# A change to a kernel

A Trainium2 kernel in raw Bass. Each change is traced through the code before it is run; then its result is given, and at the end why.

## The inputs

From the reference program:

~~~python
D_MODEL = 1024
BATCH = 1
SEQ = 1024
DEPTH = 1
DEC_BATCH = 8
DEC_SEQ = 8
PAST_LEN = 1024
PAGE_SIZE = 128
HEAD_DIM = 64
RWKV_HEADS = 4
RWKV_W = RWKV_HEADS * HEAD_DIM
W_LORA = 32
A_LORA = 32
G_LORA = 64
RWKV_PROJ = 3 * RWKV_W + W_LORA + A_LORA + G_LORA
GN_EPS = 64e-5
GMLP_GROUPS = 4
GMLP_W = GMLP_GROUPS * HEAD_DIM
CHUNK = 128
LN_EPS = 1e-5
SB_HEADS = 8
SB_W = SB_HEADS * HEAD_DIM
Q_BLOCK = 128
SB_BIAS_INIT = -6.0
D_MIX = RWKV_W + GMLP_W + SB_W
P_TOTAL = RWKV_PROJ + 2 * GMLP_W + 3 * SB_W
N_GROUPS = 4
EXPERTS_PER_GROUP = 4
N_EXPERTS = N_GROUPS * EXPERTS_PER_GROUP
TOP_K = 2
D_EXPERT = 256
N_MOD = 6
RMS_EPS = 1e-6
kernel_name = "hymba_rwkv7_gmlp_stickbreak_hmoe_step"
~~~

The reference program's inputs, by name, type and shape:

~~~text
x_prompt: float32 [1, 1024, 1024]
x_sample: float32 [8, 8, 1024]
cache_k: float32 [1, 80, 128, 8, 64]
cache_v: float32 [1, 80, 128, 8, 64]
page_table: int32 [8, 8]
state_rwkv: float32 [1, 8, 4, 64, 64]
state_rwkv_shift: float32 [1, 8, 896]
c_prompt: float32 [1, 1024]
c_sample: float32 [8, 1024]
norm1_g: float32 [1, 1024]
norm2_g: float32 [1, 1024]
w_mod: float32 [1, 1024, 6144]
b_mod: float32 [1, 6144]
w_in: float32 [1, 1024, 2944]
rwkv_mu: float32 [1, 896]
rwkv_w0: float32 [1, 256]
rwkv_w_up: float32 [1, 32, 256]
rwkv_a0: float32 [1, 256]
rwkv_a_up: float32 [1, 32, 256]
rwkv_g_up: float32 [1, 64, 256]
rwkv_k_k: float32 [1, 256]
rwkv_k_a: float32 [1, 256]
rwkv_r_k: float32 [1, 4, 64]
rwkv_ln_g: float32 [1, 256]
rwkv_ln_b: float32 [1, 256]
gmlp_ln_g: float32 [1, 256]
gmlp_ln_b: float32 [1, 256]
gmlp_ws: float32 [1, 4, 128, 128]
gmlp_bs: float32 [1, 4, 128]
sb_bias: float32 [1, 8]
w_out: float32 [1, 1024, 1024]
router_g_w: float32 [1, 1024, 4]
router_g_b: float32 [1, 4]
router_e_w: float32 [1, 1024, 16]
router_e_b: float32 [1, 16]
exp_wg: float32 [1, 16, 1024, 256]
exp_wu: float32 [1, 16, 1024, 256]
exp_wd: float32 [1, 16, 256, 1024]
final_g: float32 [1024]
~~~

## The kernel

This version passes the check below. Parts that the changes do not touch are left out, as marked.

~~~python
from contextlib import ExitStack
import numpy as np
import concourse.bass as bass
from concourse import mybir
F32 = mybir.dt.float32
I32 = mybir.dt.int32
U32 = mybir.dt.uint32
ALU = mybir.AluOpType
ACT = mybir.ActivationFunctionType
AXX = mybir.AxisListType.X
P = 128
D = 1024
KT = D // P
SEQ, SB, ST = 1024, 8, 8
NS = SB * ST
TOK = SEQ + NS
NT = SEQ // P
COLS = ((0, 512), (512, 1024), (1024, TOK))
HD = 64
# ... lines 20 to 22 left out
GW, GG = 256, 4
SBW, SH = 512, 8
OG = RPROJ
OQ = OG + 2 * GW
PAGE, NPAGE = 128, 8
# ... lines 28 to 33 stand in the diff
DECAY = float(np.exp(-0.5))
def each(eng, n, body, unroll=2):
    full = n // unroll
    if full > 1:
        with eng.Fori(0, full) as i:
# ... lines 39 to 45 left out
def ahead(eng, n, front, back, lead=1, back_first=False):
# ... lines 47 to 49 left out
    def both(t, u, r):
        if back_first:
            back(t, u, r)
        front(t + lead, (u + lead) % 2, r + (u + lead) // 2)
        if not back_first:
            back(t, u, r)
# ... lines 56 to 60 left out
def wait_apart(eng, sem, value, passed):
    eng.wait_ge(sem, value)
    eng.sem_inc(passed, 1)
class Phase:
    passed = []
# ... lines 66 to 70 left out
    def __exit__(self, *_):
        self.passed.extend(self.semaphores)
# ... lines 73 to 76 left out
    def clear_passed(self):
        if self.passed:
            self.nc.clear_and_free_semaphores(list(self.passed))
            self.passed.clear()
    def sb(self, name, shape, dt=F32):
        return self.ctx.enter_context(self.nc.sbuf_tensor(f"{self.name}_{name}", shape, dt))
    def ps(self, name, shape, dt=F32):
        return self.ctx.enter_context(self.nc.psum_tensor(f"{self.name}_{name}", shape, dt))
    def sem(self, name):
        self.semaphores.append(self.nc.alloc_semaphore(name=f"{self.name}_{name}"))
        return self.semaphores[-1]
def bc(ap, axis, n):
    return ap.unsqueeze(axis).to_broadcast([*ap.shape[:axis], n, *ap.shape[axis:]])
def constants(nc, ph, keep):
    ident, head_ones, neg_from, neg_ones = (keep[k] for k in ("ident", "head_ones", "neg_from", "neg_ones"))
    built = ph.sem("const_built")
    def build(pool):
        def fill(ap, value):
            nc.gpsimd.memset(ap, value).then_inc(built, 1)
        for at, half in enumerate((0, HD)):
            fill(head_ones[half:half + HD, half:half + HD], 1.0)
            pool.wait_ge(built, 2 * at + 1)
            fill(head_ones[half:half + HD, HD - half:P - half], 0.0)
            pool.wait_ge(built, 2 * at + 2)
# ... lines 101 to 104 left out
        pool.wait_ge(built, 8)
        nc.gpsimd.affine_select(out=ident[:, :], in_=ident[:, :], compare_op=ALU.not_equal, fill=1.0,
                                base=0, pattern=[[-1, P]], channel_multiplier=1).then_inc(built, 1)
        nc.gpsimd.affine_select(out=neg_from[:, :], in_=neg_from[:, :], compare_op=ALU.is_ge, fill=0.0,
                                base=0, pattern=[[-1, P]], channel_multiplier=1).then_inc(built, 1)
        pool.wait_ge(built, 10)
# ... lines 111 to 121 left out
def front(nc, T, keep):
    hT, v_sb, v_g, R, c_T, ident = (keep[x_] for x_ in ("hT", "v_sb", "v_g", "R", "c_T", "ident"))
    MR, RING, QUADS = SB + 1, 4, P // MOD_M
# ... lines 125 to 129 left out
    with Phase(nc, "fr") as ph:
# ... lines 131 to 137 left out
        rows = ph.sb("sums", [P, MOD_COLS])
# ... lines 139 to 142 left out
        build, built = constants(nc, ph, keep)
        names = ("c_loaded bias_loaded silu_done c_turned cT_zeroed cT_ready sq_done ms_done rt_done rstd_done scaled turned "
                 "h_kept mod_step rows_kept mod_turned mod_ready h_by_dve h_by_act s_scaled s_ready v_done vg_kept vs_kept")
        s = {x_: ph.sem(x_) for x_ in names.split()}
        x_loaded = [ph.sem(f"x_loaded{n}") for n in range(NT + 1)]
        w_loaded = [ph.sem(f"w_loaded{u}") for u in range(RING)]
        wv_loaded = ph.sem("wv_loaded")
# ... lines 150 to 153 left out
        with ph.block() as block:
# ... lines 155 to 178 left out
            def _(pool):
                build(pool)
                h_s = hT[:, :, SEQ:TOK].rearrange("p k (b t) -> p k b t", b=SB)
                pool.wait_ge(s["h_kept"], NT + 1)
                pool.wait_ge(s["mod_ready"], 2)
                for k in range(KT):
                    last = nc.gpsimd.tensor_tensor(h_s[:, k, :, :], h_s[:, k, :, :], bc(gain_T[:, k, 0:SB], 2, ST), ALU.mult)
                last.then_inc(s["s_scaled"], 1)
                pool.wait_ge(s["s_scaled"], 1)
                for k in range(KT):
                    last = nc.gpsimd.tensor_tensor(h_s[:, k, :, :], h_s[:, k, :, :], bc(shift_T[:, k, 0:SB], 2, ST), ALU.add)
                last.then_inc(s["s_ready"], 1)
# ... lines 191 to 219 left out
            def _(pe):
                pe.wait_ge(built, 10)
# ... lines 222 to 224 left out
                nc.tensor.transpose(ps_c[:, KT, 0:KT], g_rows[:, :], ident[0:KT, 0:KT]).then_inc(s["c_turned"], 1)
# ... lines 226 to 322 left out
def chunk_masks(nc, pool, keep, built):
    masks, own, I2, ident = (keep[x_] for x_ in ("masks", "own", "I2", "ident"))
    count = [0]
    def step(ins):
        count[0] += 1
        ins.then_inc(built, 1)
        pool.wait_ge(built, count[0])
    def select(ap, op, base, pattern, mult):
        step(nc.gpsimd.affine_select(out=ap, in_=ap, compare_op=op, fill=0.0, base=base, pattern=pattern,
                                     channel_multiplier=mult))
    for h in range(2):
        rows = slice(h * HD, h * HD + HD)
# ... lines 335 to 340 left out
        for ap, pattern in ((masks["s"][rows, :, :], [[0, 3], [-ST, SB], [0, ST]]), (own[rows, :], [[-ST, SB]])):
# ... lines 342 to 345 left out
def rwkv_project(nc, T, keep, mod_rows):
    hT, R, B, ends, gates = (keep[x_] for x_ in ("hT", "R", "B", "ends", "rwkv_g"))
    mT, c_T, head_ones, ident, last_rows = (keep[x_] for x_ in ("mT", "c_T", "head_ones", "ident", "last_rows"))
# ... lines 349 to 358 left out
    for at in ((6, 1), (6, 2)):
        mods_at.pop(at)
    for at in ((3, 2), (4, 2), (5, 2)):
# ... lines 362 to 369 left out
    with Phase(nc, "rp") as ph:
# ... lines 371 to 400 left out
        with ph.block() as block:
# ... lines 402 to 454 left out
            def _(pool):
                chunk_masks(nc, pool, keep, s["masks_built"])
# ... lines 457 to 632 left out
            def _(dve):
                V = nc.vector
                count = [0]
                def step(ins):
                    count[0] += 1
                    ins.then_inc(s["did"], 1)
                    dve.wait_ge(s["did"], count[0])
# ... lines 640 to 728 left out
def rwkv_chunks(nc, T, keep):
    gates = keep["rwkv_g"]
    R, B, mT, ends = keep["R"], keep["B"], keep["mT"], keep["ends"]
# ... lines 732 to 735 left out
    L_, N_ = 0, 1
# ... lines 737 to 742 left out
    with Phase(nc, "rc") as ph:
        RING = 3
# ... lines 745 to 752 left out
        S, S_sum = ph.sb("S", [P, 2, 2, C]), ph.sb("S_sum", [P, 2, C])
# ... lines 754 to 773 left out
        with ph.block() as block:
# ... lines 775 to 798 left out
            def _(pe):
# ... lines 800 to 857 left out
                def square(n, k):
                    L, N = pw[:, (k - 1) % RING, L_, :, :], pw[:, (k - 1) % RING, N_, :, :]
# ... lines 860 to 1101 left out
                    def step(i, ins):
                        ins.then_inc(g["normed"], 1)
                        dve.wait_ge(g["normed"], STEPS_OF_NORM * n + i)
# ... lines 1105 to 1223 left out
def gated_mlp(nc, T, keep):
    hT, mT, v_g, ident = keep["hT"], keep["mT"], keep["v_g"], keep["ident"]
    G = GG * NT
    parts = [(slice(0, P), slice(0, NT), G, 0), (slice(0, NS), slice(NT, NT + 1), GG, 1)]
    with Phase(nc, "gm") as ph:
# ... lines 1229 to 1242 left out
        def groups(t, part, size=None):
            rows, tiles, n, _ = part
            return t[rows, tiles, :].rearrange("p t (g c) -> p (t g) c", c=HD)
        with ph.block() as block:
# ... lines 1247 to 1266 left out
            def _(pool):
                nc.gpsimd.memset(ws_s[:, :, :], 0.0).then_inc(zeroed, 1)
                pool.wait_ge(loaded, 16 * (3 + 2 * GG + SB))
                nc.gpsimd.affine_select(out=ws[:, :, :], in_=ws[:, :, :], compare_op=ALU.is_ge, fill=0.0, base=0,
                                        pattern=[[0, GG], [-1, P]], channel_multiplier=1).then_inc(masked, 1)
                nc.gpsimd.affine_select(out=ws_s[:, :, :], in_=ws_s[:, :, :], compare_op=ALU.is_ge, fill=0.0, base=0,
                                        pattern=[[0, GG], [-1, NS]], channel_multiplier=1).then_inc(masked, 1)
# ... lines 1274 to 1304 left out
            def _(act):
                for rows, tiles, _, _ in parts:
                    nc.scalar.activation(v_g[rows, tiles, :], v_g[rows, tiles, :], ACT.Gelu_apprx_tanh).then_inc(gelus, 1)
                for i, (rows, _, n, _) in enumerate(parts):
                    act.wait_ge(did, LN_STEPS // 2 * i + 6)
                    nc.scalar.activation(st[2][rows, i, 0:n], st[1][rows, i, 0:n], ACT.Sqrt).then_inc(rooted, 1)
                for f, ps in enumerate((ps_u, ps_u1)):
                    act.wait_ge(u_done, f + 1)
                    nc.scalar.activation(mT[:, 2 + f, :], ps[:, 0:TOK], ACT.Gelu_apprx_tanh).then_inc(u_kept, 1)
                act.wait_ge(turned, 1)
                nc.scalar.activation(wsT[:, :, :].rearrange("p g t -> p (g t)"), ps_s[:, :], ACT.Copy).then_inc(turned_kept, 1)
                nc.scalar.activation(ws_sT[:, :, :].rearrange("p g t -> p (g t)"), ps_u[0:NS, 0:GG * NS],
                                     ACT.Copy).then_inc(turned_kept, 1)
            @block.vector
            def _(dve):
                count = [0]
                def step(ins):
                    count[0] += 1
                    ins.then_inc(did, 1)
                    dve.wait_ge(did, count[0])
                for i, part in enumerate(parts):
                    rows, tiles, n, _ = part
# ... lines 1327 to 1353 left out
def attention(nc, T, keep):
    hT, mT, v_sb, v_new, qs, ks = (keep[x_] for x_ in ("hT", "mT", "v_sb", "v_new", "qs", "ks"))
    ident = keep["ident"]
# ... lines 1357 to 1360 left out
    HALVES = [slice(0, HD), slice(HD, P)]
# ... lines 1362 to 1371 left out
    turned_at, count = {}, 0
# ... lines 1373 to 1381 left out
    with Phase(nc, "at") as ph:
# ... lines 1383 to 1399 left out
        with ph.block() as block:
# ... lines 1401 to 1428 left out
            def _(pool):
                nc.gpsimd.tensor_copy(v_new[:, :], v_sb[0:NS, NT, :])
                def mask(n, h):
                    at = slice(tile_of(n) * P, tile_of(n) * P + P)
                    pool.wait_ge(g["z_read"], 2 * first_chunk[n] + h + 1)
                    for t, fill in ((free[n % 2][:, h, at], 1.0), (A[:, n % 2, h, at], 0.0)):
                        last = nc.gpsimd.affine_select(out=t, in_=t, compare_op=ALU.is_gt, fill=fill, base=0, pattern=[[-1, P]],
                                                       channel_multiplier=1)
                    last.then_inc(g["masked"], 1)
                for n in range(UNITS):
                    for h in range(2):
                        mask(n, h)
# ... lines 1441 to 1620 left out
def sampled_attention(nc, T, keep):
    mT, v_new, qs, ks = keep["mT"], keep["v_new"], keep["qs"], keep["ks"]
    ident = keep["ident"]
# ... lines 1624 to 1629 left out
    with Phase(nc, "sa") as ph:
# ... lines 1631 to 1656 left out
        with ph.block() as block:
            @block.sync
            def _(sp):
                sp.wait_ge(g["bias_zeroed"], 1)
                for h in range(SH):
                    at = h // 2 * GROUP + h % 2 * ST
                    sp.dma_start(bias[at:at + ST, :], T["sb_bias"][:, h:h + 1].to_broadcast([ST, 1])).then_inc(g["bias_loaded"], 16)
                def load_keys(b, half):
                    sp.wait_ge(g["turned"], (b - 2) * NPAGE + (half + 1) * HALF)
                    load_half(sp, T["cache_k"], k[b % 2][:, half * HALF:(half + 1) * HALF, :], table, b, half, k_loaded[b % 2][half])
                for b in range(2, SB):
                    for half in range(2):
                        load_keys(b, half)
                for n in range(EARLY, EARLY + 2):
                    at = PROJECT_ORDER[n] * P
                    sp.dma_start(keep["rp_w"][:, n % 2, :, :], T["w_in"].rearrange("(k p) n -> p k n", p=P)[:, :, at:at + P]).then_inc(keep["rp_w_loaded"][n % 2], 16)
            @block.gpsimd
            def _(pool):
                def load_values(b, half):
                    i = 2 * b + half
                    if i >= V_SLOTS:
                        pool.wait_ge(g["values_done"], i - V_SLOTS + 1)
                    load_half(pool, T["cache_v"], v[i % V_SLOTS], table, b, half, v_loaded[i % V_SLOTS])
                nc.gpsimd.memset(bias[:, :], 0.0).then_inc(g["bias_zeroed"], 1)
                nc.gpsimd.iota(row_i[:, :], pattern=[[0, 1]], base=0, channel_multiplier=1).then_inc(g["counted"], 1)
                nc.gpsimd.iota(step_i[:, :], pattern=[[1, ST]], base=0, channel_multiplier=0).then_inc(g["counted"], 1)
                for b in range(SB):
                    for half in range(2):
                        load_values(b, half)
# ... lines 1686 to 1798 left out
            def _(dve):
                V = nc.vector
                count = [0]
                def step(ins):
                    count[0] += 1
                    ins.then_inc(g["ready"], 1)
                    dve.wait_ge(g["ready"], count[0])
# ... lines 1806 to 1858 left out
                def keep_output(b):
                    dve.wait_ge(g["y_turned"], b + 1)
                    for x_ in range(2):
                        rows, at = slice(x_ * HD, x_ * HD + HD), slice(x_ * ST, (x_ + 1) * ST)
                        V.tensor_tensor(mT[rows, KT - FT:KT, SEQ + b * ST:SEQ + (b + 1) * ST], ps_o[rows, :, at],
                                        y_new[rows, :, b, at], ALU.add).then_inc(g["y_kept"], 1)
# ... lines 1865 to 1879 left out
def out_project(nc, T, keep, mod_rows, h2_rows):
    mT, x1, logits, ident = keep["mT"], keep["x1"], keep["logits"], keep["ident"]
    NL = NGR + NE
    with Phase(nc, "op") as ph:
# ... lines 1884 to 1899 left out
        s = {x_: ph.sem(x_) for x_ in names.split()}
        stored = keep["h2_stored"]
        x_loaded = [ph.sem(f"x_loaded{x_}") for x_ in range(2)]
        with ph.block() as block:
            @block.sync
            def _(sp):
                x_tiles = T["x_prompt"].rearrange("(n p) d -> p n d", p=P)
                load_mod(sp, gate["p"], mod_rows, 2, s["gate_loaded"])
                sp.dma_start(x1[:, 0:2, :], x_tiles[:, 0:2, :]).then_inc(x_loaded[0], 16)
# ... lines 1909 to 1913 left out
                sp.dma_start(x1[:, 2:NT, :], x_tiles[:, 2:NT, :]).then_inc(x_loaded[1], 16)
                sp.dma_start(x1[0:NS, NT, :], T["x_sample"]).then_inc(x_loaded[1], 16)
# ... lines 1916 to 1918 left out
                def store(n, u, r):
                    m = rows_of(n)
                    sp.wait_ge(s["h2_done"], n + 1)
                    sp.dma_start(h2_rows[bass.ds(n * P, m), :], h2[0:m, u, :]).then_inc(stored[u], 16)
                each(sp, NT + 1, store)
            @block.gpsimd
            def _(pool):
                nc.gpsimd.memset(wr[:, :, :], 0.0).then_inc(s["padded"], 1)
                pool.sem_inc(s["product_done"], 2)
                def stage(n, u, r):
                    m = rows_of(n)
                    pool.wait_ge(s["product_done"], n + 1)
                    nc.gpsimd.tensor_copy(m_t[:, u, :, 0:m], mT[:, :, bass.ds(n * P, m)]).then_inc(s["staged"], 1)
# ... lines 1932 to 1939 left out
            def _(pe):
# ... lines 1941 to 1982 left out
                def both(n, u, r, first=False, sampled=False):
                    turn(n, u)
                    if not first:
                        add(n - 1)
                    if sampled:
                        product_sampled(n + 2, u)
                        route(n, u)
                        return
                    product(n + 2, u, 0)
                    route(n, u)
                    product(n + 2, u, 1)
# ... lines 1994 to 2009 left out
            def _(act):
# ... lines 2011 to 2013 left out
                act.sem_inc(s["ht_kept"], 1)
                act.sem_inc(s["groups_kept"], 1)
# ... lines 2016 to 2031 left out
                def both(n, u, r):
                    evacuate(n, u, r)
                    stats(n + 1, (u + 1) % 2, r)
                    keep_groups(n)
# ... lines 2036 to 2046 left out
            def _(dve):
                dve.sem_inc(s["gated_done"], 2)
                for u in range(2):
                    dve.sem_inc(stored[u], 16)
                dve.sem_inc(s["logits_kept"], 1)
                dve.sem_inc(s["routed"], 1)
                nc.vector.memset(logits[:, NT, :], 0.0).then_inc(s["gains"], 1)
# ... lines 2054 to 2064 left out
                def norm(n, u, r):
# ... lines 2066 to 2091 left out
                    dve.wait_ge(stored[u], r * 16 + 16)
# ... lines 2093 to 2096 left out
                def keep_logits(n, u, r):
                    m = rows_of(n)
                    dve.wait_ge(s["routed"], n + 2)
                    nc.vector.tensor_tensor(logits[0:m, bass.ds(n, 1), :].squeeze(1), ps_l[0:m, 0:NL], br[0:m, :],
# ... lines 2101 to 2113 stand in the diff
        eng.wait_ge(keep["routed"], 1)
        return eng.value_load(unit_expert[0:1, EU:EU + 1], min_val=ROUNDS_MIN - 1, max_val=ROUNDS - 1)
    def unit_of(u, r, last):
        return r + last + 1 if u else r
    def rounds(eng, last, first, body):
        with eng.Fori(first, ROUNDS - 1) as r:
            with eng.If(last > r):
                body(r)
    with Phase(nc, "ex") as ph:
        low_first = ph.sb("low_first", [P, EG])
# ... lines 2124 to 2130 stand in the diff
        picks = ph.sb("picks", [P, N, 2, EG])
        tmp = ph.sb("tmp", [P, N, NGR, EG])
        chosen, place = ph.sb("chosen", [P, N * 2, NE]), ph.sb("place", [P, N * 2, NE])
        run, same = ph.sb("run", [P, NE, N * 2 + 1]), ph.sb("same", [P, NE, N * 2 + 1])
        counts = ph.sb("counts", [P, NE, N * 2 + 1])
        tiles, first = ph.sb("tiles", [P, NE]), ph.sb("first", [P, NE])
        cmp1, cmp2, cmp3 = ph.sb("cmp1", [P, NE, MAX_TILES]), ph.sb("cmp2", [P, NE, NE]), ph.sb("cmp3", [P, EU, NE])
        slot_f, expert_f = ph.sb("slot_f", [P, N * 2]), ph.sb("expert_f", [P, EU + 1])
        slot_i, part_i = ph.sb("slot_i", [P, N * 2], I32), ph.sb("part_i", [P, 2, N * 2], I32)
        part_f = ph.sb("part_f", [P, 2, N * 2])
        unit_token, row_hot = ph.sb("unit_token", [P, N * 2, EU]), ph.sb("row_hot", [P, N * 2, UNIT])
        used, cmp4 = ph.sb("used", [P, 1]), ph.sb("cmp4", [P, EU // 2 - 1])
        iota_i, iota_j, iota_r = ph.sb("iota_i", [P, EU], I32), ph.sb("iota_j", [P, MAX_TILES], I32), ph.sb("iota_r", [P, UNIT], I32)
        flat = lambda t, size: t[:, :, :].rearrange("p k t -> p (k t)")[:, 0:size]
# ... lines 2145 to 2154 stand in the diff
        ps_tokens = ps_h[:, :, :].rearrange("p k c -> p (k c)")[:, 0:EU]
# ... lines 2156 to 2162 stand in the diff
            @block.sync
            def _(sp):
                last = last_round(sp)
                def expert_of(unit):
                    return sp.value_load(unit_expert[0:1, bass.ds(unit, 1)], min_val=0, max_val=NE - 1)
# ... lines 2168 to 2176 left out
                def load_w1(u, r):
                    def load_half(e, half, loaded):
                        ks = slice(half * (KT // 2), (half + 1) * (KT // 2))
                        for x_, name in enumerate(("exp_wg", "exp_wu")):
                            sp.dma_start(w1[:, u, x_, ks, :],
                                         T[name][bass.ds(e, 1), :, :].squeeze(0).rearrange("(p k) f -> p k f", k=KT)[:, ks, :]).then_inc(loaded, 16)
                    def load(e):
                        load_half(e, 0, w1_loaded[u])
                        wait_apart(sp, s["gu_done"], r * 2 + u + 1, s["passed"])
                        load_half(e, 1, w1_rest[u])
                    def skip():
                        sp.sem_inc(w1_loaded[u], 32)
                        wait_apart(sp, s["gu_done"], r * 2 + u + 1, s["passed"])
                        sp.sem_inc(w1_rest[u], 32)
                    wait_apart(sp, s["gu_half"], r * 2 + u + 1, s["passed"])
                    unless_held(u, r, load, skip)
                def load_wd(u, r):
# ... lines 2194 to 2196 left out
                    wait_apart(sp, s["down_done"], r * 2 + u + 1, s["passed"])
                    unless_held(u, r, load, lambda: sp.sem_inc(wd_loaded[u], 16))
                def both(r):
                    load_w1(1, r)
                    load_wd(0, r)
                    load_w1(0, r + 1)
                    load_wd(1, r)
                load_w1(0, 0)
                both(0)
                rounds(sp, last, 1, both)
# ... lines 2207 to 2234 stand in the diff
                pool.wait_ge(keep["h2_stored"][0], 16 + 16 * (NT // 2 + 1))
                pool.wait_ge(keep["h2_stored"][1], 16 + 16 * (NT // 2))
                pool.wait_ge(s["tokens_kept"], 1)
                def gather(r):
                    wait_apart(pool, s["turned"], r + 1, s["x_free"])
                    for u, rows in enumerate(HALVES):
                        nc.gpsimd.tensor_copy(here[rows, :], token[rows, bass.ds(unit_of(u, r, last), 1)]).then_inc(s["here"], 1)
# ... lines 2242 to 2258 stand in the diff
                pe.wait_ge(did, HOT)
                for n in range(N):
                    for c in range(2):
# ... lines 2262 to 2267 left out
                pe.sem_inc(s["turned"], 1)
                pe.sem_inc(s["gu_half"], 2)
                pe.sem_inc(s["gu_done"], 2)
                pe.sem_inc(s["down_done"], 2)
                def turn(r):
                    pe.wait_ge(s["gathered"], r * 16 + 16)
                    wait_apart(pe, s["x_kept"], r + 1, s["turn_passed"])
# ... lines 2275 to 2297 left out
                def down(i, u, r):
                    pe.wait_ge(wd_loaded[u], r * 16 + 16)
                    pe.wait_ge(s["hid_kept"], i + 2)
                    pe.wait_ge(s["y_kept"], i + 1)
                    for k in range(FK):
                        for x_, rows in enumerate(HALVES):
                            final = nc.tensor.matmul(ps_y[rows, u, :], hid_T[:, k, :], wd[:, u, k, x_ * (D // 2):(x_ + 1) * (D // 2)],
                                                    start=(k == 0), stop=(k == FK - 1))
                    final.then_inc(s["down_done"], 1)
                turn(0)
                gate_up(0, 0, 0)
                gate_up(1, 1, 0)
                pe.wait_ge(s["tokens_kept"], 1)
                turn_hidden(0, 0)
                def both(r):
                    turn(r + 1)
                    for u in range(2):
                        i = r * 2 + u
                        down(i, u, r)
                        turn_hidden(i + 1, (u + 1) % 2)
                        gate_up(i + 2, u, r + 1)
# ... lines 2319 to 2323 left out
            def _(act):
                for i, (t, after) in enumerate(((gl, 6), (el, 16))):
                    act.wait_ge(did, after)
                    nc.scalar.activation(t[:, :, :], t[:, :, :], ACT.Exp).then_inc(exped, 1)
# ... lines 2328 to 2358 stand in the diff
                def step(ins):
                    count[0] += 1
                    ins.then_inc(did, 1)
                    dve.wait_ge(did, count[0])
# ... lines 2363 to 2394 left out
                assert count[0] == PICKED, count[0]
                step(V.tensor_tensor(two[:, :], gates[:, :, 0], gates[:, :, 1], ALU.add))
# ... lines 2397 to 2407 stand in the diff
                step(V.tensor_tensor_scan(backward(run), backward(same), backward(counts), 0.0, ALU.mult, ALU.add))
                step(V.tensor_tensor(cmp1[:, :, :], bc(run[:, :, 0], 2, MAX_TILES), bc(starts[:, :], 1, NE), ALU.is_gt))
                step(V.tensor_reduce(tiles[:, :], cmp1[:, :, :], axis=AXX, op=ALU.add))
                step(V.tensor_tensor(cmp2[:, :, :], bc(tiles[:, :], 1, NE), experts_before[:, :, :], ALU.mult))
                step(V.tensor_reduce(first[:, :], cmp2[:, :, :], axis=AXX, op=ALU.add))
                by_choice = lambda ap: ap.rearrange("p e n -> p n e")
                step(V.tensor_tensor(place[:, :, :], by_choice(run[:, :, 1:]), by_choice(ps_before), ALU.subtract))
                step(V.scalar_tensor_tensor(place[:, :, :], bc(first[:, :], 1, 2 * N), float(UNIT), place[:, :, :], ALU.mult, ALU.add))
# ... lines 2416 to 2431 stand in the diff
                step(V.tensor_scalar(expert_f[:, 0:EU], expert_f[:, 0:EU], -1.0, None, ALU.add))
                step(V.tensor_reduce(used[:, :], tiles[:, :], axis=AXX, op=ALU.add))
                step(V.tensor_tensor(cmp4[:, :], used[:, :].to_broadcast([P, EU // 2 - 1]),
                                     tiles_at[:, :].rearrange("p (t u) -> p t u", u=2)[:, 1:, 0], ALU.is_gt))
                step(V.tensor_reduce(expert_f[:, EU:EU + 1], cmp4[:, :], axis=AXX, op=ALU.add))
                step(V.tensor_copy(unit_expert[:, :], expert_f[:, :]))
                assert count[0] == EXPERT, count[0]
# ... lines 2439 to 2445 stand in the diff
                dve.sem_inc(s["hid_turned"], 2)
                def keep_x(r):
# ... lines 2448 to 2450 left out
                def up(i, u):
                    dve.wait_ge(s["gu_done"], i + 3)
                    dve.wait_ge(s["hid_turned"], i + 1)
                    nc.vector.tensor_copy(hid[UNIT:P, u, :], ps_g[UNIT:P, u, 0:DE]).then_inc(s["upped"], 1)
                def keep_hidden(i):
                    dve.wait_ge(s["hid_turned"], i + 3)
                    dve.wait_ge(s["down_done"], i + 2)
# ... lines 2458 to 2464 stand in the diff
                def both(r):
                    keep_x(r + 1)
                    keep_hidden(r * 2 + 1)
                    up(r * 2 + 2, 0)
                    keep_hidden(r * 2 + 2)
# ... lines 2470 to 2487 stand in the diff
        diag = ph.sb("diag", [P, 4, 2, P])
        mixed, squares = ph.sb("mixed", [P, 2, D]), ph.sb("squares", [P, D])
# ... lines 2490 to 2493 left out
        s = {x_: ph.sem(x_) for x_ in names.split()}
        gathered = keep["gathered"]
# ... lines 2496 to 2504 stand in the diff
                    m = rows_of(n)
                    sp.wait_ge(s["y_done"], n + 1)
                    out = T["y_sample"] if m == NS else y_tiles[n, :, :]
                    sp.dma_start(out, y[0:m, n % 2, :]).then_inc(stored[n % 2], 16)
                for u in range(2):
                    sp.wait_ge(stored[u], 16 * len(range(u, NT + 1, 2)))
            @block.tensor
            def _(pe):
                for n in range(NT + 1):
                    m = rows_of(n)
                    pe.wait_ge(gathered[n], 32)
                    pe.wait_ge(s["weighted"], 2 * n + 2)
                    if n >= 4:
                        pe.wait_ge(s["mixed"], n - 3)
                    for half in range(2):
                        at = slice(half * (D // 2), (half + 1) * (D // 2))
                        for c in range(2):
                            last = nc.tensor.matmul(ps[0:m, n % 4, at], diag[0:m, n % 4, c, 0:m], rows_at(n)[0:m, c, at],
                                                    start=(c == 0), stop=(c == 1))
                    last.then_inc(s["added"], 1)
            @block.scalar
            def _(act):
                nc.scalar.preload_act_table(ACT.Sqrt)
                def weigh(n):
# ... lines 2529 to 2531 left out
                    for c in range(2):
                        nc.scalar.activation(diag[0:m, n % 4, c, 0:m], ident[0:m, 0:m], ACT.Copy,
                                             scale=gates[0:m, n, c:c + 1]).then_inc(s["weighted"], 1)
                def stats(n):
# ... lines 2536 to 2539 left out
                    nc.scalar.activation(squares[0:m, :], x1[0:m, n, :], ACT.Square, accum_out=ss[0:m, n:n + 1]).then_inc(s["sq_done"], 1)
# ... lines 2541 to 2549 left out
            def _(dve):
                dve.wait_ge(keep["gate2_loaded"], (2 + SB) * 16)
                def add(n):
# ... lines 2553 to 2559 left out
                    nc.vector.tensor_tensor(x1[0:m, n, :], x1[0:m, n, :], mixed[0:m, n % 2, :], ALU.add).then_inc(s["summed"], 1)
                def norm(n):
# ... lines 2562 to 2568 left out
                    if n >= 2:
                        dve.wait_ge(stored[n % 2], 16 * (n // 2))
# ... lines 2571 to 2577 left out
                norm(NT - 1)
                norm(NT)
def build(nc, T, scratch):
# ... lines 2581 to 2587 stand in the diff
        keep["mT"], keep["hT"] = whole.sb("mT", [P, KT, TOK]), whole.sb("hT", [P, KT, TOK])
        keep["w_out"] = keep["hT"][:, :, :].rearrange("p k t -> p (k t)")[:, 0:KT * D].rearrange("p (k d) -> p k d", k=KT)
        keep["w_out_loaded"] = [whole.sem(f"w_out_loaded{x_}") for x_ in range(2)]
        keep["c_T"] = whole.sb("c_T", [P, KT, MOD_M])
        keep["ones"] = whole.sb("ones", [1, MOD_M])
        keep["v_stored"], keep["h2_stored"] = whole.sem("v_stored"), [whole.sem(f"h2_stored{u}") for u in range(2)]
        with Phase(nc, "rwkv") as rw:
            keep["R"], keep["B"] = rw.sb("R", [P, RF, TOK]), rw.sb("B", [P, 2, 2, TOK])
# ... lines 2596 to 2598 left out
            keep["last_rows"], keep["shift_stored"] = rw.sb("last_rows", [SB + 1, RF, P]), rw.sem("shift_stored")
            with Phase(nc, "kv") as kv:
# ... lines 2601 to 2603 left out
                keep["table"], keep["table_loaded"] = kv.sb("table", [1, SB * NPAGE], I32), kv.sem("table_loaded")
                keep["pages"] = [t[:, 0:NPAGE * SBW].rearrange("p (n c) -> p n c", n=NPAGE) for t in (
                    keep["R"][:, :, :].rearrange("p f t -> p (f t)"), keep["B"][:, :, :, :].rearrange("p x f t -> p (x f t)"))]
                keep["k_loaded"] = [[kv.sem(f"k_loaded{u}{half}") for half in range(2)] for u in range(2)]
                with Phase(nc, "mix") as mix:
                    keep["v_sb"] = mix.sb("v_sb", [P, NT + 1, SBW])
                    keep["v_g"] = mix.sb("v_g", [P, NT + 1, GW])
                    keep["w_u_loaded"], keep["at_w_loaded"] = mix.sem("w_u_loaded"), [mix.sem(f"at_w_loaded{x_}") for x_ in range(2)]
# ... lines 2612 to 2615 left out
                keep["rp_w"], keep["rp_w_loaded"] = kv.sb("rp_w", [P, 2, KT, P]), [kv.sem(f"rp_w_loaded{u}") for u in range(2)]
                sampled_attention(nc, T, keep)
                rwkv_project(nc, T, keep, mod_rows)
# ... lines 2619 to 2625 stand in the diff
        keep["final"], keep["gate2_loaded"] = whole.sb("final", [P, D]), whole.sem("gate2_loaded")
# ... lines 2627 to 2633 stand in the diff
INPUTS = ['x_prompt', 'x_sample', 'cache_k', 'cache_v', 'page_table', 'state_rwkv', 'state_rwkv_shift', 'c_prompt',
          'c_sample', 'norm1_g', 'norm2_g', 'w_mod', 'b_mod', 'w_in', 'rwkv_mu', 'rwkv_w0', 'rwkv_w_up', 'rwkv_a0',
# ... lines 2636 to 2650 left out
def program(nc, inputs):
    arrays, T = {}, {}
# ... lines 2653 to 2656 left out
        T[name] = nc.dram_tensor(f"in_{name}", a.shape, mybir.dt.from_np(a.dtype), kind="ExternalInput").ap()
    for name, shape, _ in OUTPUTS:
        T[name] = nc.dram_tensor(f"out_{name}", shape, F32, kind="ExternalOutput").ap()
    def scratch(name, shape, dt=F32):
        return nc.dram_tensor(name, tuple(shape), dt, kind="Internal").ap()
# ... lines 2662 to 2670 left out
~~~

## The check

Each version is built for the chip and then run in the instruction-level simulator with its race detector on. The run must end, and the outputs must be finite and agree with the reference within bounds. A version can fail by a data race, a semaphore race, a deadlock, NaN or inf, wrong values, a read of memory that it has not written, or a refusal by the build. The simulator fills memory that was never written with NaN and refuses most reads of bytes that still belong to an earlier tile.

## Change 1, to the kernel above

~~~diff
--- before.py
+++ after.py
@@ -28,6 +28,7 @@
 NE, DE, NGR = 16, 256, 4
 UNIT = 64
 EU = -(-((2 * TOK + NE * (UNIT - 1)) // UNIT) // 2) * 2
+SPARE_ROWS = EU * P
 C = 64
 NC = SEQ // C
 RMS_EPS, GN_EPS, LN_EPS = 1e-6, 64e-5, 1e-5
@@ -2101,13 +2102,13 @@
                                             ALU.add).then_inc(s["logits_kept"], 1)
                 ahead(dve, NT + 1, norm, keep_logits)
 def experts(nc, T, keep, mod_rows, h2_rows, slot_rows):
-    logits, slots, gates, neg_ones = keep["logits"], keep["slots"], keep["gates"], keep["neg_ones"]
+    logits, gates, neg_ones = keep["logits"], keep["gates"], keep["neg_ones"]
     ident, unit_expert = keep["ident"], keep["expert"]
     N, EG = NT + 1, NE // NGR
     MAX_TILES = -(-TOK // UNIT)
     FK, ROUNDS = DE // P, EU // 2
     HALVES = [slice(0, UNIT), slice(UNIT, P)]
-    PICKED, PLACED, HOT, EXPERT = 34, 54, 61, 68
+    PICKED, PLACED, HOT, EXPERT = 34, 53, 59, 66
     ROUNDS_MIN = (2 * TOK // UNIT + 1) // 2
     LOG_UNIT = UNIT.bit_length() - 1
     def last_round(eng):
@@ -2124,7 +2125,7 @@
         before = ph.sb("before", [P, P])
         experts_before = ph.sb("experts_before", [P, NE, NE])
         starts, tiles_at, rows_at = ph.sb("starts", [P, MAX_TILES]), ph.sb("tiles_at", [P, EU]), ph.sb("rows_at", [P, UNIT])
-        token_i, token_f = ph.sb("token_i", [P, N], I32), ph.sb("token_f", [P, N])
+        token_i, token_f = ph.sb("token_i", [P, N, 2], I32), ph.sb("token_f", [P, N, 2])
         gl, el = ph.sb("gl", [P, N, EG]), ph.sb("el", [P, N, EG])
         top, total, pg, two = (ph.sb(x_, [P, N]) for x_ in ("top", "total", "pg", "two"))
         key, pick_g = ph.sb("key", [P, N, EG]), ph.sb("pick_g", [P, N, EG])
@@ -2145,10 +2146,12 @@
         w1 = flat(keep["mT"], 4 * KT * DE).rearrange("p (u x k f) -> p u x k f", u=2, x=2, k=KT)
         wd = flat(keep["hT"], 2 * FK * D).rearrange("p (u k d) -> p u k d", u=2, k=FK)
         token, here = ph.sb("token", [P, EU], U32), ph.sb("here", [P, 1], U32)
+        spare_i, spare_f, place_at = ph.sb("spare_i", [P, EU], I32), ph.sb("spare_f", [P, EU]), ph.sb("place_at", [P, EU])
+        second, number, held = (ph.sb(x_, [P, EU]) for x_ in ("second", "number", "held"))
+        dest, there = ph.sb("dest", [P, EU], U32), [ph.sb(f"there{u}", [P, 1], U32) for u in range(2)]
         x, xt = ph.sb("x", [P, D]), ph.sb("xt", [P, KT, P])
         hid, hid_T = ph.sb("hid", [P, 2, DE]), ph.sb("hid_T", [P, FK, UNIT])
-        y, zeros = ph.sb("y", [P, 2, D // 2]), ph.sb("zeros", [P, D])
-        zeros_ready, zeros_stored = ph.sem("zeros_ready"), ph.sem("zeros_stored")
+        y = ph.sb("y", [P, 2, D // 2])
         ps_x, ps_g = ph.ps("ps_x", [P, KT, P]), ph.ps("ps_g", [P, 2, 2 * DE])
         ps_h, ps_y = ph.ps("ps_h", [P, FK, P]), ph.ps("ps_y", [P, 2, D // 2])
         ps_before, ps_total = (ps_y[:, x_, 0:NE * N * 2].rearrange("p (e n) -> p e n", e=NE) for x_ in range(2))
@@ -2156,7 +2159,7 @@
         built, did, exped, counted, tabled = (ph.sem(x_) for x_ in ("built", "did", "exped", "counted", "tabled"))
         keep["routed"] = ph.sem("routed")
         names = ("turned x_kept tokens_kept here gu_half gu_done gated upped hid_turned half_kept hid_kept down_done y_kept "
-                 "gathered passed turn_passed x_free all_stored")
+                 "gathered passed turn_passed x_free y_passed all_stored there dest_made")
         s = {x_: ph.sem(x_) for x_ in names.split()}
         w1_loaded, w1_rest, wd_loaded, stored = ([ph.sem(f"{x_}{u}") for u in range(2)] for x_ in ("w1_loaded", "w1_rest", "wd_loaded", "stored"))
         with ph.block() as block:
@@ -2207,28 +2210,26 @@
                 load_w1(1, last)
                 load_wd(0, last)
                 load_wd(1, last)
-                sp.wait_ge(zeros_ready, 1)
-                with sp.Fori(ROUNDS_MIN, ROUNDS) as r:
-                    with sp.If(r > last):
-                        sp.dma_start(slot_rows[bass.ds(r * 2 * UNIT, 2 * UNIT), :], zeros[:, :]).then_inc(zeros_stored, 16)
-                    with sp.Else():
-                        sp.sem_inc(zeros_stored, 16)
-                sp.wait_ge(zeros_stored, (ROUNDS - ROUNDS_MIN) * 16)
+                for u in range(2):
+                    wait_apart(sp, stored[u], last * 16 + 16, s["all_stored"])
+                sp.wait_ge(s["all_stored"], 2)
+                load_rows(sp, keep, slot_rows)
             @block.gpsimd
             def _(pool):
                 nc.gpsimd.memset(before[:, :], -1.0).then_inc(built, 1)
                 nc.gpsimd.memset(experts_before[:, :, :], 1.0).then_inc(built, 1)
-                nc.gpsimd.iota(token_i[:, :], pattern=[[P, N]], base=0, channel_multiplier=1).then_inc(built, 1)
+                nc.gpsimd.iota(token_i[:, :, :], pattern=[[P, N], [TOK, 2]], base=1, channel_multiplier=1).then_inc(built, 1)
                 nc.gpsimd.iota(iota_i[:, :], pattern=[[1, EU]], base=0, channel_multiplier=0).then_inc(built, 1)
                 nc.gpsimd.iota(iota_j[:, :], pattern=[[UNIT, MAX_TILES]], base=0, channel_multiplier=0).then_inc(built, 1)
                 nc.gpsimd.iota(iota_r[:, :], pattern=[[1, UNIT]], base=0, channel_multiplier=0).then_inc(built, 1)
-                pool.wait_ge(built, 6)
+                nc.gpsimd.iota(spare_i[:, :], pattern=[[P, EU]], base=0, channel_multiplier=1).then_inc(built, 1)
+                pool.wait_ge(built, 7)
                 nc.gpsimd.affine_select(out=before[:, :], in_=before[:, :], compare_op=ALU.is_gt, fill=0.0, base=0,
                                         pattern=[[1, P]], channel_multiplier=-1).then_inc(built, 1)
                 nc.gpsimd.affine_select(out=experts_before[:, :, :], in_=experts_before[:, :, :], compare_op=ALU.is_gt,
                                         fill=0.0, base=0, pattern=[[1, NE], [-1, NE]], channel_multiplier=0).then_inc(built, 1)
                 nc.gpsimd.memset(same[:, :, :], 1.0).then_inc(built, 1)
-                pool.wait_ge(built, 9)
+                pool.wait_ge(built, 10)
                 nc.gpsimd.memset(same[:, :, 2 * N:], 0.0).then_inc(built, 1)
                 nc.gpsimd.memset(counts[:, :, 2 * N:], 0.0).then_inc(built, 1)
                 last = last_round(pool)
@@ -2242,17 +2243,28 @@
                     wait_apart(pool, s["here"], r * 2 + 2, s["x_free"])
                     nc.gpsimd.indirect_dma_start(x[:, :], None, h2_rows, bass.IndirectOffsetOnAxis(
                         ap=here[:, 0:1], axis=0)).then_inc(s["gathered"], 16)
+                pool.sem_inc(s["there"], 2)
+                def scatter(u, r, count):
+                    wait_apart(pool, s["y_kept"], count, s["y_passed"])
+                    nc.gpsimd.tensor_copy(there[u][:, :], dest[:, bass.ds(unit_of(u, r, last), 1)]).then_inc(s["there"], 1)
+                    wait_apart(pool, s["there"], count, s["y_passed"])
+                    nc.gpsimd.indirect_dma_start(slot_rows, bass.IndirectOffsetOnAxis(ap=there[u][:, 0:1], axis=0),
+                                                 y[:, u, :], None).then_inc(stored[u], 16)
                 gather(0)
-                nc.gpsimd.memset(zeros[:, :], 0.0).then_inc(zeros_ready, 1)
-                pool.wait_ge(zeros_ready, 1)
-                rounds(pool, last, 1, gather)
-                gather(last)
-                pool.wait_ge(s["all_stored"], 2)
-                pool.wait_ge(zeros_stored, (ROUNDS - ROUNDS_MIN) * 16)
-                gather_rows(nc, keep, slot_rows, range(GATHERED_FIRST))
+                gather(1)
+                pool.wait_ge(s["dest_made"], 1)
+                with pool.Fori(0, ROUNDS - 2) as r:
+                    with pool.If(last > r + 1):
+                        gather(r + 2)
+                        for u in range(2):
+                            scatter(u, r, r * 2 + u + 3)
+                for u in range(2):
+                    scatter(u, last - 1, last * 2 + u + 1)
+                for u in range(2):
+                    scatter(u, last, last * 2 + u + 3)
             @block.tensor
             def _(pe):
-                pe.wait_ge(built, 8)
+                pe.wait_ge(built, 9)
                 pe.wait_ge(did, PICKED)
                 for out, w in ((ps_before, before), (ps_total, neg_ones)):
                     nc.tensor.matmul(out, w[:, :], chosen[:, :, :].rearrange("p n e -> p e n"), start=True, stop=True).then_inc(counted, 1)
@@ -2328,31 +2340,25 @@
                 last = last_round(act)
                 act.sem_inc(s["y_kept"], 2)
                 act.sem_inc(s["gated"], 2)
-                for u in range(2):
-                    act.sem_inc(stored[u], 32)
                 def front(i, u, r):
                     act.wait_ge(s["gu_done"], i + 3)
                     act.wait_ge(s["hid_turned"], i + 1)
                     nc.scalar.activation(hid[0:UNIT, u, :], ps_g[0:UNIT, u, 0:DE], ACT.Silu).then_inc(s["gated"], 1)
                 def back(i, u, r):
                     act.wait_ge(s["down_done"], i + 3)
-                    act.wait_ge(stored[u], r * 32 + 32)
+                    if not (isinstance(r, int) and r == 0):
+                        act.wait_ge(stored[u], r * 16)
                     nc.scalar.activation(y[:, u, :], ps_y[:, u, :], ACT.Copy).then_inc(s["y_kept"], 1)
-                    act.wait_ge(s["y_kept"], i + 3)
-                    for x_, rows in enumerate(HALVES):
-                        act.dma_start(slot_rows[bass.ds(unit_of(u, r, last) * UNIT, UNIT), x_ * (D // 2):(x_ + 1) * (D // 2)],
-                                      y[rows, u, :]).then_inc(stored[u], 16)
                 def both(r):
                     for u in range(2):
                         back(r * 2 + u, u, r)
                         front(r * 2 + u + 2, u, r + 1)
                 front(0, 0, 0)
                 front(1, 1, 0)
-                rounds(act, last, 0, both)
+                both(0)
+                rounds(act, last, 1, both)
                 back(last * 2, 0, last)
                 back(last * 2 + 1, 1, last)
-                for u in range(2):
-                    wait_apart(act, stored[u], last * 32 + 64, s["all_stored"])
             @block.vector
             def _(dve):
                 count = [0]
@@ -2397,11 +2403,11 @@
                 step(V.tensor_tensor(two[:, :], two[:, :], total[:, :], ALU.mult))
                 step(V.reciprocal(pg[:, :], two[:, :]))
                 step(V.tensor_tensor(gates[:, :, :], gates[:, :, :], bc(pg[:, :], 2, 2), ALU.mult))
-                dve.wait_ge(built, 11)
+                dve.wait_ge(built, 12)
                 step(V.tensor_copy(starts[:, :], iota_j[:, :]))
                 step(V.tensor_copy(tiles_at[:, :], iota_i[:, :]))
                 step(V.tensor_copy(rows_at[:, :], iota_r[:, :]))
-                step(V.tensor_copy(token_f[:, :], token_i[:, :]))
+                step(V.tensor_copy(token_f[:, :, :], token_i[:, :, :]))
                 dve.wait_ge(counted, 2)
                 step(V.tensor_scalar(counts[:, :, 0:2 * N], ps_total, -1.0, None, ALU.mult))
                 backward = lambda t: t[:, :, :].rearrange("p e n -> p (e n)")[:, ::-1]
@@ -2416,16 +2422,14 @@
                 step(V.tensor_tensor(place[:, :, :], place[:, :, :], chosen[:, :, :], ALU.mult))
                 step(V.tensor_reduce(slot_f[:, :], place[:, :, :], axis=AXX, op=ALU.add))
                 step(V.tensor_copy(slot_i[:, :], slot_f[:, :]))
-                step(V.tensor_copy(slots[:, :], slot_f[:, :]))
                 assert count[0] == PLACED, count[0]
                 step(V.tensor_scalar(part_i[:, 0, :], slot_i[:, :], LOG_UNIT, None, ALU.logical_shift_right))
                 step(V.tensor_scalar(part_i[:, 1, :], slot_i[:, :], UNIT - 1, None, ALU.bitwise_and))
                 step(V.tensor_copy(part_f[:, :, :], part_i[:, :, :]))
                 step(V.tensor_tensor(row_hot[:, :, :], bc(part_f[:, 1, :], 2, UNIT), bc(rows_at[:, :], 1, 2 * N), ALU.is_equal))
                 step(V.tensor_tensor(unit_token[:, :, :], bc(part_f[:, 0, :], 2, EU), bc(tiles_at[:, :], 1, 2 * N), ALU.is_equal))
-                for c in range(2):
-                    mine = unit_token[:, :, :].rearrange("p (n c) u -> p n c u", c=2)[:, :, c, :]
-                    step(V.tensor_tensor(mine, mine, bc(token_f[:, :], 2, EU), ALU.mult))
+                numbers = token_f[:, :, :].rearrange("p n c -> p (n c)")
+                step(V.tensor_tensor(unit_token[:, :, :], unit_token[:, :, :], bc(numbers, 2, EU), ALU.mult))
                 assert count[0] == HOT, count[0]
                 step(V.tensor_tensor(cmp3[:, :, :], bc(tiles_at[:, :], 2, NE), bc(first[:, :], 1, EU), ALU.is_ge))
                 step(V.tensor_reduce(expert_f[:, 0:EU], cmp3[:, :, :], axis=AXX, op=ALU.add))
@@ -2439,7 +2443,9 @@
                 dve.sem_inc(keep["routed"], 1)
                 last = last_round(dve)
                 dve.wait_ge(tabled, 1)
-                V.tensor_copy(token[:, :], ps_tokens).then_inc(s["tokens_kept"], 1)
+                step(V.tensor_scalar(second[:, :], ps_tokens, float(TOK) + 0.5, -float(TOK), ALU.is_gt, ALU.mult))
+                step(V.tensor_tensor(number[:, :], second[:, :], ps_tokens, ALU.add))
+                V.tensor_scalar(token[:, :], number[:, :], -1.0, 0.0, ALU.add, ALU.max).then_inc(s["tokens_kept"], 1)
                 dve.sem_inc(s["x_kept"], 1)
                 dve.sem_inc(s["upped"], 2)
                 dve.sem_inc(s["hid_kept"], 1)
@@ -2458,7 +2464,18 @@
                     nc.vector.tensor_copy(hid_T[:, :, :], ps_h[:, :, 0:UNIT]).then_inc(s["half_kept"], 1)
                     dve.wait_ge(s["half_kept"], i + 1)
                     nc.vector.tensor_tensor(hid_T[:, :, :], hid_T[:, :, :], ps_h[:, :, UNIT:P], ALU.mult).then_inc(s["hid_kept"], 1)
+                def make_dest():
+                    for half, rows in enumerate(HALVES):
+                        step(V.memset(place_at[rows, :], float(SPARE_ROWS - 2 + half)))
+                    step(V.tensor_copy(spare_f[:, :], spare_i[:, :]))
+                    step(V.tensor_tensor(place_at[:, :], place_at[:, :], spare_f[:, :], ALU.subtract))
+                    step(V.tensor_scalar(held[:, :], number[:, :], 0.5, None, ALU.is_gt))
+                    step(V.tensor_tensor(number[:, :], number[:, :], second[:, :], ALU.subtract))
+                    step(V.scalar_tensor_tensor(place_at[:, :], number[:, :], 2.0, place_at[:, :], ALU.mult, ALU.add))
+                    step(V.tensor_tensor(place_at[:, :], place_at[:, :], held[:, :], ALU.mult))
+                    V.tensor_tensor(dest[:, :], place_at[:, :], spare_f[:, :], ALU.add).then_inc(s["dest_made"], 1)
                 keep_x(0)
+                make_dest()
                 up(0, 0)
                 up(1, 1)
                 keep_hidden(0)
@@ -2470,18 +2487,18 @@
                     up(r * 2 + 3, 1)
                 rounds(dve, last, 0, both)
                 keep_hidden(last * 2 + 1)
-GATHERED_FIRST = 2
 def token_rows(keep, n):
     of_tile = lambda t, at: t[:, :, :].rearrange("p k t -> p (k t)")[:, at * 2 * D:(at + 1) * 2 * D].rearrange("p (c d) -> p c d", c=2)
     return of_tile(keep["mT"], n) if n < 4 else of_tile(keep["hT"], n - 4) if n < NT else keep["final_rows"][:, :, :]
-def gather_rows(nc, keep, slot_rows, tiles):
-    for n in tiles:
+def load_rows(sp, keep, slot_rows):
+    for n in range(NT + 1):
         m = rows_of(n)
         for c in range(2):
-            nc.gpsimd.indirect_dma_start(token_rows(keep, n)[0:m, c, :], None, slot_rows, bass.IndirectOffsetOnAxis(
-                ap=keep["slots"][0:m, n * 2 + c:n * 2 + c + 1], axis=0)).then_inc(keep["gathered"][n], 16)
-def combine(nc, T, keep, slot_rows):
-    x1, slots, gates, ident = keep["x1"], keep["slots"], keep["gates"], keep["ident"]
+            at = SPARE_ROWS + 2 * (c * TOK + n * P)
+            sp.dma_start(token_rows(keep, n)[0:m, c, :],
+                         slot_rows[at:at + 2 * m, :].rearrange("(t h) d -> t (h d)", h=2)).then_inc(keep["gathered"][n], 16)
+def combine(nc, T, keep):
+    x1, gates, ident = keep["x1"], keep["gates"], keep["ident"]
     gate, final = keep["gate2"], keep["final"]
     with Phase(nc, "cb") as ph:
         rows_at = lambda n: token_rows(keep, n)
@@ -2496,9 +2513,6 @@
         stored = [ph.sem(f"stored{u}") for u in range(2)]
         y_tiles = T["y_prompt"].rearrange("(n p) d -> n p d", p=P)
         with ph.block() as block:
-            @block.gpsimd
-            def _(pool):
-                gather_rows(nc, keep, slot_rows, range(GATHERED_FIRST, NT + 1))
             @block.sync
             def _(sp):
                 for n in range(NT + 1):
@@ -2581,7 +2595,7 @@
     keep = {}
     Phase.passed = []
     mod_rows = scratch("mod_rows", [SB + 1, 6 * D])
-    h2_rows, slot_rows = scratch("h2_rows", [TOK, D]), scratch("slot_rows", [EU * UNIT, D])
+    h2_rows, slot_rows = scratch("h2_rows", [TOK, D]), scratch("slot_rows", [SPARE_ROWS + 2 * 2 * TOK, D // 2])
     with Phase(nc, "all") as whole:
         for name in ("ident", "head_ones", "neg_from", "neg_ones"):
             keep[name] = whole.sb(name, [P, P])
@@ -2619,7 +2633,6 @@
             rwkv_chunks(nc, T, keep)
         keep["x1"] = whole.sb("x1", [P, NT + 1, D])
         keep["logits"] = whole.sb("logits", [P, NT + 1, NGR + NE])
-        keep["slots"] = whole.sb("slots", [P, 2 * (NT + 1)], U32)
         keep["gates"] = whole.sb("gates", [P, NT + 1, 2])
         keep["expert"] = whole.sb("expert", [P, EU + 1], I32)
         keep["gate2"] = {"p": whole.sb("gate2_p", [P, D]), "s": whole.sb("gate2_s", [NS, D])}
@@ -2627,7 +2640,7 @@
         out_project(nc, T, keep, mod_rows, h2_rows)
         keep["final_rows"], keep["gathered"] = whole.sb("final_rows", [P, 2, D]), [whole.sem(f"gathered{n}") for n in range(NT + 1)]
         experts(nc, T, keep, mod_rows, h2_rows, slot_rows)
-        combine(nc, T, keep, slot_rows)
+        combine(nc, T, keep)
     nc.all_engine_barrier()
     whole.clear_passed()
     nc.all_engine_barrier()
~~~

### Trace

1. Hunks in order.
 - `SPARE_ROWS = EU * P`. The `slots` unpack goes. `PICKED, PLACED, HOT, EXPERT` becomes 34, 53, 59, 66.
 - `token_i`/`token_f` gain a choice axis. New SBUF: `spare_i`, `spare_f`, `place_at`, `second`, `number`, `held`, `dest`, `there0/1`. `zeros` and its two semaphores go. New semaphores: `y_passed`, `there`, `dest_made`.
 - SP: the zero fill goes; waits on `stored` and `load_rows` come.
 - Pool: one more iota, `built` waits 7 and 10, `scatter`, a new loop.
 - PE: `built` 9. ACT: stores removed, `stored` counts by 16, round 0 peeled.
 - DVE: `built` 12, wider `token_f`, one multiply, `second`/`number`/`token`, `make_dest`.
 - `gather_rows` becomes `load_rows`; `combine` loses its Pool block. `slot_rows` is [SPARE_ROWS + 4*TOK, 512]; `keep["slots"]` goes.

2. Constants. TOK = 1088; (2176+1008)//64 = 49, so EU = 50, ROUNDS = 25, ROUNDS_MIN = 17, `last` in 16..24. SPARE_ROWS = 6400; `slot_rows` has 10752 rows of 512.

3. Do the step counts agree? One copy before PLACED is gone: 53. Then shift, and, copy, row_hot, unit_token, one multiply: 59. Then cmp3, reduce, add, used, cmp4, reduce, copy: 66. All asserts hold. The later `step` calls continue `did` on DVE alone.

4. `built`: two memsets and five iotas make 7; two affine_selects 8 and 9; `memset(same)` 10; the last two memsets 12. PE needs `before` (8) and waits 9; DVE waits 12, covering `spare_i` and `token_i`. These agree.

5. Numbers. The iota gives 1 + 128n + p + 1088c, flattened `(n c)` as `unit_token` is. Choice 0 gives 1..1088, choice 1 gives 1089..2176. `second` is -1088 where the number exceeds 1088.5; `number` is token+1, or 0 in an empty position. `token = max(number-1, 0)` is a legal gather index in both cases. Each DVE instruction has at most one PSUM tensor (`ps_tokens` beside `second`), inside the Trainium skill's PSUM limit for VectorE. The hot matmul is in lines left out; whether it excludes the phantom rows of tile 8 is not printed.

6. Is `ps_h` overwritten while `ps_tokens` is still read? Both reads are `step`s before the `token` instruction that raises `tokens_kept`, and PE has `pe.wait_ge(s["tokens_kept"], 1)` before `turn_hidden(0, 0)`. Closed.

7. `make_dest`. `place_at` starts at 6398+half, minus spare, plus 2*(`number - second`), which is twice the original number; times `held`, plus spare. A held position gives 6398 + half + 2(token+1+1088c) = 6400 + 2(token+1088c) + half, largest 10751. An empty one gives 128e+p, in 0..6399. All indices are unique, as the Trainium skill's DMA page requires within one scatter. All values are exact in fp32. Each dependent operation is preceded by a `step` wait; `number` is overwritten only after `token` read it, since `keep_x(0)` in between follows a gather that waited for `tokens_kept`.

8. Do the halves match? `ps_y[rows, u, :]` holds output half x_ on `HALVES[x_]`, for unit row p mod 64. `dest` on partitions 64..127 needs the same unit's tokens. `gather` already reads `token[rows, ...]` on the upper half for units last+1 onward, and the whole `ps_tokens` is read; the writing lines are left out, and nothing printed contradicts both halves holding full columns.

9. Pool trips. `gather(0)`, `gather(1)` (waits `turned` ≥ 2, given by `turn(0)`), `dest_made`. r=0: `gather(2)` waits `turned` ≥ 3, which is `turn(1)` at the head of PE `both(0)`. Then `scatter(0,0,3)`: `y_kept` starts at 2 and ACT `back(0)` makes 3; `there` is 2+1 = 3. `scatter(1,0,4)` likewise. Middle r=10: `gather(12)` waits 13, given by `turn(11)`, whose x came from r=9; scatters wait 23, 24. With last=24, r runs to 22, `gather(24)` is last, then scatters of rounds 23 (49, 50) and 24 (51, 52). With last=16, r stops acting after 14, then rounds 15 and 16. The unit index peaks at 24+24+1 = 49.

10. Can ACT and Pool wait on each other? ACT `back` of round 1 waits `stored[u]` ≥ 16, from scatter(u,0), issued after `gather(2)`, which needs only `turn(1)`. PE reaches `turn(2)` through downs needing `y_kept` ≤ 2, already present. Round r needs scatter r-1, which needs `y_kept` from round r-1. The chain only goes backwards. Final `back` waits last*16, exactly the earlier scatters. No cycle.

11. Reuse of `y[:, u]` and `there[u]`. ACT overwrites y only after `stored[u]` ≥ 16r. Pool overwrites `there[u]` only after `y_kept` shows that same back passed, so the DMA reading the offsets has landed. One DMA per `stored[u]` is in flight, so a full count means landing, as the Trainium skill's DMA page states. `dest` is read after `dest_made`.

12. Two scatters (u=0 and u=1) can be in flight into `slot_rows` together. Do they overlap? By step 7 their rows differ for held and spare alike, so no byte is shared.

13. SP end. It waits `stored[u]` ≥ last*16+16 for both, then loads. Rows start at 6400+2(1088c+128n), length 2m, ending at 10752; `(t h) d -> t (h d)` joins the halves written at 2t and 2t+1. Each token has both choices placed once, so every row read was written. Destinations in `mT` and `hT` overlay `w1` and `wd`: the last scatter follows the last down, and PE's gate_ups precede it, matmuls completing in order. `final_rows` and `gathered` exist before `experts`. The loads may outlive the block but touch nothing of the `ex` phase; PE in `combine` waits `gathered[n]` ≥ 32, both DMAs.

14. Space: 4096 bytes of `zeros` leave, about 1.5 KiB arrives. Semaphores grow by one. No printed user of `slots` remains.

15. Forecast. No printed line fails. The riskiest new access is the pair of unordered scatters into `slot_rows`, closed by the unique `dest` values; the reuse of `y` is closed by `act.wait_ge(stored[u], r * 16)`. What remains open is the omitted hot matmul and a detector that might treat indirect writes as covering the whole tensor. A pass is expected.

Verdict before the run: it passes the check (chance of passing: 82 in 100).

### Result

The version failed with a data race.

~~~text
RaceCondition: Serialization hazard (Pool instruction with Q7 core 4 reading SBUF partitions 64-79 then Pool instruction with Q7 core 0 reading SBUF partitions 64-79): the earlier instruction completes at semaphore $193 >= 16 and engine Pool has only waited for $193 >= 0 when the current instruction issues; two Q7 cores both reading, or both writing, the same 16 SBUF partitions at the same time can corrupt data and hang the Pool engine (seen on trn2 hardware). Make the Pool engine wait for the earlier instruction's completion before it issues the current one.
Earlier instruction:
I-12346 :  PL DMACopy out=[dt.float32@slot_rows_set:[[512, 10752], [1, 512]]] in=[dt.float32@ex_y_set:[[1024, 128], [1, 512]], dt.uint32@ex_there0_set:[[1, 128], [1, 1]], R[Pool_last_index_12344]] queue=qPoolDynamic mode=Copy oob_is_err=True cce_op=AluOpType.bypass single_packet=False ant_dge_precooked=False  update:S[ex_stored0]+=16
Current instruction:
I-12313 :  PL TensorCopy out=[dt.uint32@ex_here_set+64:[[1, 64], [1, 1]]] in=[dt.uint32@ex_token_set:R[Pool_tmp_12320][[50, 64], [1, 1]]]  update:S[ex_here]++1
~~~

## Trying a fix

No step found this. The message pairs `scatter(0, r, ...)`'s indirect DMA with a later `gather`'s `tensor_copy` into `here[rows, :]`. The DMA reads `there0` on 128 partitions, so core 4 reads 64-79. The copy reads `token` from partition 64, and cores count from there, so core 0 reads 64-79. The DMA completes at `$193 >= 16`, its `stored0`; Pool has waited for 0. `gather` waits on `turned`, which orders only earlier gathers. The change put scatters between gathers on Pool but left the wait on `stored[u]` to ACT and SP. The u=1 scatter has the same gap. Pool must wait for both counts, `r * 16 + 16`, before the next `gather`. The loop's end serves: its next scatter raises `stored[u]` only afterwards, and the tail's scatters have no `gather` after them.

~~~diff
--- before.py
+++ after.py
@@ -2259,4 +2259,6 @@
                         for u in range(2):
                             scatter(u, r, r * 2 + u + 3)
+                        for u in range(2):
+                            wait_apart(pool, stored[u], r * 16 + 16, s["y_passed"])
                 for u in range(2):
                     scatter(u, last - 1, last * 2 + u + 1)
~~~

After round r each `stored[u]` has received r+1 scatters, so `r * 16 + 16` covers both offset reads before the next upper-half copy. The awaited DMAs are already issued and need no later Pool instruction, so no cycle arises. No storage or semaphore is added; `y_passed` reaches at most 146. Later increments follow the wait in Pool order. A fault hidden in the final row loads or left-out lines is the main risk; a pass is likelier. Chance of passing: 80 in 100.

The patched version passed the check.

The pass confirms that the missing waits on `stored[u]` were the fault; the patched version was not run on a chip. The patch cures it. It gives up letting scatters stay in flight beside the next `gather`. Two places get more order than needed: the lower-half copy, which starts at partition 0, and the last taken trip, which no `gather` follows. No run separated the u=0 and u=1 waits. The words "orders only earlier gathers" above are too narrow: through PE's wait on `y_kept` and ACT's wait on `stored[u]`, `turned` also orders scatters of older rounds, but not those of the trip just ended. The line that raises `turned` is among the lines left out.

## Why change 1 failed

The message gives the rule: two Q7 cores may not both read, or both write, the same 16 partitions at once, so Pool's program order is not enough between such instructions. Before the change Pool's loop issued only gather DMAs, and `turned` follows PE's `pe.wait_ge(s["gathered"], ...)`, so each had completed before the next upper-half copy. By the message, the overlap can corrupt data and hang Pool, as seen on trn2, so a run on a chip could go wrong.

The trace in hindsight. Step 9 ran exactly this sequence, `gather(r + 2)` then two scatters, but checked only semaphore values and the unit index; step 10 added only deadlock. Steps 11 and 12 tested the scatters for overwritten `y` and `there[u]` and for overlapping rows in `slot_rows`. No step set a scatter beside the next Pool compute instruction and compared start partitions, or considered that two reads can conflict.

The printed code shows the pair: `there[u][:, 0:1]` starts at 0, `token[rows, ...]` with `rows = slice(UNIT, P)` starts at 64, and in the failing version no Pool line waits on `stored`. Step 8 even quoted the upper-half read, but for its contents only. The patched version leaves both accesses as they are and adds the wait between them.

Step 15 therefore named the wrong access as riskiest, and its "No printed line fails" is false. The counts in steps 3, 4 and 9 hold.

To carry over. When an instruction that makes Q7 cores read or write SBUF, such as an indirect DMA that reads its offsets there, is added to the Pool queue, set it beside every Pool compute instruction that can issue before its completion is waited for, the next loop trip included. Compare start partitions for two reads as well as for two writes, since a compute start of 64 puts core 0 on partitions 64-79.
